# A change to a kernel

A Trainium2 kernel in Tile for eight cores. Each change is traced through the code before it is run; then its result is given, and at the end why.

## The inputs

From the reference program:

~~~python
D_MODEL = 1024
BATCH = 1
SEQ = 512
DEPTH = 2
GRID_W = 64
CTX_LEN = 256
HEAD_DIM = 64
MIX_WIDTH = D_MODEL
ATT_WIDTH = MIX_WIDTH // 2
RET_WIDTH = MIX_WIDTH // 4
FOURIER_WIDTH = MIX_WIDTH - ATT_WIDTH - RET_WIDTH
ATT_Q_HEADS = ATT_WIDTH // HEAD_DIM
ATT_KV_HEADS = ATT_Q_HEADS // 4
ATT_GROUP = ATT_Q_HEADS // ATT_KV_HEADS
KV_WIDTH = ATT_KV_HEADS * HEAD_DIM
WINDOW = 128
BLOCK = 128
RET_HEADS = RET_WIDTH // HEAD_DIM
RET_CHUNK = 128
FOURIER_GROUPS = 4
FOURIER_DIM = FOURIER_WIDTH // FOURIER_GROUPS
PROJ_SIZES = (ATT_WIDTH, KV_WIDTH, KV_WIDTH, RET_WIDTH, RET_WIDTH, RET_WIDTH, RET_WIDTH, RET_WIDTH, FOURIER_WIDTH)
PROJ_WIDTH = ATT_WIDTH + 2 * KV_WIDTH + 5 * RET_WIDTH + FOURIER_WIDTH
D_FF = 4 * D_MODEL
N_MOD = 6
ROPE_BASE = 10000.0
EPS = 1e-6
NEG_INF = -1e30
kernel_name = 'hybrid_parallel_heads_dit_block'
_drawn_inputs = setup_float32
def setup_float32(seed: int = 0) -> dict:
    key = jax.random.key(0)
    ks = jax.random.split(key, 20)
    f32 = jnp.float32
    def nrm(k, shape, scale):
        return jax.random.normal(k, shape, f32) * scale
    base_logit = jnp.asarray(np.log(2.0 ** (5 + np.arange(RET_HEADS)) - 1.0), f32)
    return {
        'x': nrm(ks[0], (BATCH, SEQ, D_MODEL), 1.0),
        'c': nrm(ks[1], (BATCH, D_MODEL), 1.0),
        'ctx': nrm(ks[2], (BATCH, CTX_LEN, D_MODEL), 1.0),
        'c_ctx': nrm(ks[3], (D_MODEL,), 1.0),
        'w_mod': nrm(ks[4], (DEPTH, D_MODEL, N_MOD * D_MODEL), 0.5 * D_MODEL ** -0.5),
        'b_mod': nrm(ks[5], (DEPTH, N_MOD * D_MODEL), 0.01),
        'norm1_g': 1.0 + nrm(ks[6], (DEPTH, D_MODEL), 0.01),
        'norm2_g': 1.0 + nrm(ks[7], (DEPTH, D_MODEL), 0.01),
        'w_in': nrm(ks[8], (DEPTH, D_MODEL, PROJ_WIDTH), D_MODEL ** -0.5),
        'w_out': nrm(ks[9], (DEPTH, MIX_WIDTH, D_MODEL), MIX_WIDTH ** -0.5),
        'q_norm_g': 1.0 + nrm(ks[10], (DEPTH, HEAD_DIM), 0.01),
        'k_norm_g': 1.0 + nrm(ks[11], (DEPTH, HEAD_DIM), 0.01),
        'attn_sink': nrm(ks[12], (DEPTH, ATT_Q_HEADS), 0.5),
        'ret_decay_logit': base_logit[None, None, :] + nrm(ks[13], (DEPTH, 2, RET_HEADS), 0.1),
        'ret_gn_g': 1.0 + nrm(ks[14], (DEPTH, RET_WIDTH), 0.01),
        'fourier_w': nrm(ks[15], (DEPTH, FOURIER_GROUPS, FOURIER_DIM, FOURIER_DIM), FOURIER_DIM ** -0.5),
        'w_ff1': nrm(ks[16], (DEPTH, D_MODEL, D_FF), D_MODEL ** -0.5),
        'w_ff2': nrm(ks[17], (DEPTH, D_FF, D_MODEL), D_FF ** -0.5),
    }
def setup_float32(seed=0):
    import zlib
    import numpy as np
    out = dict(_drawn_inputs(seed))
    spreads = {}
    factors = {'norm1_g': 8.0,
     'norm2_g': 8.0,
     'q_norm_g': 8.0,
     'k_norm_g': 8.0,
     'attn_sink': 8.0,
     'ret_gn_g': 8.0}
    for name, (base, spread) in spreads.items():
        noise = np.random.default_rng([zlib.crc32(name.encode()), seed]).standard_normal(out[name].shape)
        drawn = base * np.exp(spread * noise) if base else spread * noise
        out[name] = jnp.asarray(drawn.astype(out[name].dtype))
    for name, factor in factors.items():
        out[name] = (out[name] * factor).astype(out[name].dtype)
    return out
def setup_inputs():
    return {k: jnp.asarray(v).astype(jnp.bfloat16) for k, v in setup_float32(0).items()}
~~~

## The kernel

This version passes the check below. Parts that the changes do not touch are left out, as marked.

~~~python
import contextlib
import numpy as np
import ml_dtypes
import concourse.bass as bass
from concourse import mybir
ACT = mybir.ActivationFunctionType
OP = mybir.AluOpType
AX = mybir.AxisListType
BF = mybir.dt.bfloat16
F32 = mybir.dt.float32
ALL = ("core_a", "core_b", "hbm")
GROUPS = [list(range(8))]
# ... lines 13 to 61 left out
    big[1, 512:640] = 1.0
    def dft(n):
        a = 2 * np.pi * (np.outer(np.arange(n), np.arange(n)) % n) / n
        return np.cos(a) / np.sqrt(n), np.sin(a) / np.sqrt(n)
    lc, ls = dft(512)
    xc, xs = dft(256)
    dc, ds = dft(64)
    fl = np.stack([lc.reshape(4, 128, 512), ls.reshape(4, 128, 512)], 0).transpose(2, 0, 1, 3).reshape(128, -1)
    fx = np.stack([xc.reshape(2, 128, 256), xs.reshape(2, 128, 256)], 0).transpose(2, 0, 1, 3).reshape(128, -1)
    fd = np.concatenate([dc, -ds], 1)
    b = ml_dtypes.bfloat16
    return dict(
        rope=rope.astype(np.float32),
        dec=dec.astype(np.float32),
        big=big.astype(b),
        fl=fl.astype(b),
        fx=fx.astype(b),
        fd=fd.astype(b),
    )
# ... lines 81 to 99 stand in the diff
            for it in insts:
                tc.add_manual_dep(
                    dma.ins,
                    it.ins.name,
                    mybir.DependencyInfo(mybir.DependencyClass.Sync, mybir.DependencyReason.DATA),
                    reason="pace loads",
                )
    def bcast(ap, shape):
        return ap.to_broadcast(shape)
    with contextlib.ExitStack() as es:
        cp = es.enter_context(tc.sbuf_pool(name="consts", bufs=1))
        wp = es.enter_context(tc.sbuf_pool(name="weights", bufs=1))
        ap_ = es.enter_context(tc.sbuf_pool(name="acts", bufs=1))
        sp2 = es.enter_context(tc.sbuf_pool(name="small", bufs=2))
        up = es.enter_context(tc.sbuf_pool(name="uni", bufs=1))
        u2 = es.enter_context(tc.sbuf_pool(name="uni2", bufs=1))
        pm = es.enter_context(tc.psum_pool(name="pm", bufs=3))
        pv_ = es.enter_context(tc.psum_pool(name="pv", bufs=1))
        pb = es.enter_context(tc.psum_pool(name="pb", bufs=2))
        def mm_tile():
            return pm.tile([128, 512], F32, name="mm")
# ... lines 121 to 124 left out
        at = es.enter_context(tc.sbuf_pool(name="at", bufs=1))
# ... lines 126 to 128 left out
        S.dma_start(out=cvec[:, 0:1], in_=ins["c"].rearrange("b p -> p b"))
        S.dma_start(out=cvec[:, 1:2], in_=ins["c_ctx"].rearrange("(p b) -> p b", b=1))
# ... lines 131 to 134 left out
        ident = big[:, 0:128]
# ... lines 136 to 139 left out
        xloads = [SP.dma_start(out=xt[:, 2 * j : 2 * j + 2, :], in_=xl[:, 2 * j : 2 * j + 2, :]) for j in range(2)]
        vecs = cp.tile([128, 128], BF, name="vecs")
        S.dma_start(out=vecs[0:96, :], in_=ins["b_mod"].rearrange("l (a p) -> (l a) p", p=128))
        S.dma_start(out=vecs[96:112, :], in_=ins["norm1_g"].rearrange("l (a p) -> (l a) p", p=128))
        S.dma_start(out=vecs[112:128, :], in_=ins["norm2_g"].rearrange("l (a p) -> (l a) p", p=128))
        rope = cp.tile([128, 4, 4, 64], F32, name="rope")
        xloads.append(0)
        xloads[2] = SP.dma_start(out=rope[:].rearrange("p a b c -> p (a b c)"), in_=tabs["rope"][:, :])
# ... lines 148 to 179 left out
            t, o = (wmC, b) if l else ((wmA, b) if b < 16 else (wmB, b - 16))
            return t[:, 128 * o : 128 * o + 128]
        ones = cp.tile([128, 128], BF, name="ones")
        V.memset(ones[:], 1.0 / 1024)
        epst = cp.tile([128, 1], F32, name="epst")
        V.memset(epst[:], EPS)
        eps64 = cp.tile([128, 1], F32, name="eps64")
        V.memset(eps64[:], 64 * EPS)
        one1 = cp.tile([128, 1], F32, name="one1")
        V.memset(one1[:], 1.0)
        def exchange(*xs):
            with tc.collective(replica_groups=GROUPS, shared_outs=[x[0] for x in xs], sems=len(xs)) as cc:
                incs = []
                for sem, (dst, src, kw) in zip(cc.sems, xs):
                    incs.append(cc.remote_dma_broadcast_einops(dst, src, remote_sem=sem, **kw))
                for sem, inc, x in zip(cc.sems, incs, xs):
                    cc.wait_inc(sem, inc, acquire=[x[0]])
        AG = dict(repeat="R p f -> S p R f")
# ... lines 198 to 203 stand in the diff
                T.matmul(ps[:], lhsT=ident, rhs=rhs, start=True, stop=True)
        wsend = up.tile([128, 8, 512], BF, name="wsend0", offset=16384)
        win = wp.tile([128, 8, 512], BF, name="win")
        def spread_win(wloc, wsend, engs):
            def grp(ap, d):
                n = ap.shape[1] // 64
                return bcast(ap.rearrange("p (h e) -> p h e", e=64).unsqueeze(2), [128, n, d, 64])
            def out4(c, d):
                return wsend[:, :, c : c + 64].rearrange("p (h d) e -> p h d e", d=d)
            ops = [
                (out4(256, 4), grp(wloc[:, 512:640], 4)),
                (out4(384, 4), grp(wloc[:, 640:768], 4)),
                (wsend[:, :, 0:64], wloc[:, 0:512].rearrange("p (h e) -> p h e", e=64)),
                (out4(64, 2), grp(wloc[:, 768:1024], 2)),
                (out4(320, 2), grp(wloc[:, 1024:1280], 2)),
                (out4(448, 2), grp(wloc[:, 1280:1536], 2)),
                (out4(128, 2), wloc[:, 1536:2048].rearrange("p (d h e) -> p h d e", d=2, h=4)),
                (out4(192, 2), grp(wloc[:, 2048:2304], 2)),
            ]
            r = []
            for i, (o, a) in enumerate(ops):
                e = engs[i % len(engs)]
                r.append((e.copy if e is S else e.tensor_copy)(o, a))
            return r
        spread_win(wloc, wsend, [V])
        ce = cp.tile([128, 2], F32, name="ce")
        sc = cp.tile([128, 2], BF, name="sc")
        S.activation(ce[:], cvec[:], ACT.Exp, scale=-1.0)
        V.tensor_scalar(ce[:], ce[:], 1e30, 1.0, OP.min, OP.add)
        V.reciprocal(ce[:], ce[:])
        V.tensor_tensor(sc[:], ce[:], cvec[:], OP.mult)
        mod = cp.tile([128, 2, 48, 2], F32, name="mod")
        modp0 = cp.tile([128, 32], F32, name="modp0")
# ... lines 237 to 250 stand in the diff
        ssx = cp.tile([128, 6], F32, name="ssx")
        rix = cp.tile([128, 6], F32, name="rix")
        xsq = u2.tile([128, 1024], BF, name="xsq", offset=12288)
        vt_ps = mm_tile()
        vtp = vt_ps[:].bitcast(BF)[:, 0:128]
        T.transpose(vtp, vecs[:], ident)
        vt = cp.tile([128, 128], F32, name="vt")
        V.tensor_copy(vt[:], vtp)
        bmod = vt[:, 0:96].rearrange("p (l b) -> p l b", l=2)
        ng = [vt[:, 96:112].rearrange("p (l b) -> p l b", l=2), vt[:, 112:128].rearrange("p (l b) -> p l b", l=2)]
        def load_x(t0, gate=None):
            for t in (t0, t0 + 1):
                S.activation(xsq[:], xt[:, t, :], ACT.Square, accum_out=ssx[:, t : t + 1])
            S.activation(rix[:, t0 : t0 + 2], ssx[:, t0 : t0 + 2], ACT.Ln, scale=1.0 / 1024, bias=epst[:])
            S.activation(rix[:, t0 : t0 + 2], rix[:, t0 : t0 + 2], ACT.Exp, scale=-0.5)
            for t in (t0, t0 + 1):
# ... lines 267 to 278 stand in the diff
        gain = cp.tile([128, 2, 2, 2, 8], F32, name="gain")
        def make_gain(l, n):
            for s in range(2):
# ... lines 282 to 287 stand in the diff
        def fold_gain(l, engs, streams=(1, 0)):
            r = []
            for s in streams:
                for k in range(8):
                    r.append(engs[s].tensor_scalar(ws[s][:, k, :], win[:, k, :], gain[:, l, 0, s, k : k + 1], None, OP.mult))
            return r
        def fold_shift(l):
            V.tensor_copy(shb[:], mod[:, l, 0:8, :])
            ps = mm_tile()
# ... lines 297 to 303 stand in the diff
            for h in range(2):
                ps = mm_tile()
                pt = ps[:].bitcast(BF)
                for j in range(4):
                    T.transpose(pt[:, 96 * j : 96 * j + 96], xtok[:, 128 * (4 * h + j) : 128 * (4 * h + j) + 128], ident[0:96, 0:96])
                S.copy(xT[:, 4 * h : 4 * h + 4, :].rearrange("p a b -> p (a b)"), pt[:, 0:384])
        GC = cp.tile([128, 5, 2, 128], F32, name="GC")
        GS = cp.tile([128, 4, 2, 128], F32, name="GS")
        def rope_tables(l, eng, gate):
            r = []
            for i in range(2):
                r.append(eng.tensor_copy(GC[:, 4, i, 0:64], qkg8[:, l, i, :]))
                if l == 0:
                    r.append(eng.memset(GC[:, 4, i, 64:128], 1.0 if i == 0 else 0.125))
            for i in range(2):
                g = bcast(qkg8[:, l, i, :].unsqueeze(1), [128, 4, 64])
                r.append(eng.tensor_tensor(GC[:, 0:4, i, 0:64], rope[:, 0, :, :], g, OP.mult))
                r.append(eng.tensor_tensor(GS[:, :, i, 0:64], rope[:, 1, :, :], g, OP.mult))
            if l == 0:
                for i in range(2):
                    mul = 1.0 if i == 0 else 0.125
                    r.append(eng.tensor_scalar(GC[:, 0:4, i, 64:128], rope[:, 2, :, :], mul, None, OP.mult))
                    r.append(eng.tensor_scalar(GS[:, :, i, 64:128], rope[:, 3, :, :], mul, None, OP.mult))
            gate_on(r, gate)
        qkg8 = cp.tile([128, 2, 2, 64], F32, name="qkg8")
        gate_on(G.tensor_copy(qkg8[:, :, 0, :], qkg[:, :, 0, :]), m0r)
        gate_on(G.tensor_scalar(qkg8[:, :, 1, :], qkg[:, :, 1, :], 8.0, None, OP.mult), m0r)
        rope_tables(0, G, m0r)
        lg = cp.tile([128, 2], F32, name="lg")
        lt = cp.tile([128, 2], F32, name="lt")
        D = cp.tile([128, 2, 128], F32, name="D")
        xiT = cp.tile([128, 2, 128], BF, name="xiT")
        wco = cp.tile([128, 2, 6, 6], F32, name="wco")
        wcs = cp.tile([128, 2, 32], BF, name="wcs")
        def decay_consts():
            dl = sml[:, 2:4]
# ... lines 340 to 346 stand in the diff
                G.tensor_tensor(D[:, l, :], D[:, l, :], dec[:, 128:256], OP.mult)
                S.activation(xiT[:, l, :], dec[:, 256:384], ACT.Exp, scale=lg[:, l : l + 1])
                w_ = wco[:, l, :, :].rearrange("p s t -> p (s t)")
                S.activation(w_, dec[:, 384:420], ACT.Exp, scale=lg[:, l : l + 1])
                G.tensor_tensor(w_, w_, dec[:, 420:456], OP.mult)
        def fourier_consts():
            for l in range(2):
                ps = mm_tile()
                T.matmul(ps[:, 0:32], lhsT=fd[:], rhs=fw[:, l, :], start=True, stop=True)
                S.copy(wcs[:, l, :].rearrange("p (j q) -> p j q", j=2), ps[:, 0:32].rearrange("p (q j) -> p j q", j=2))
        sq_last = [None]
        def rms(lo, hi):
            w = hi - lo
            sq = ap_.tile([128, 8, w], BF, name=f"sq{w}")
            if w == 64:
                sq_last[0] = sq[:].rearrange("p b f -> p (b f)")
            S.activation(sq[:], xT[:, :, lo:hi], ACT.Square)
            ps = mm_tile()
            for k in range(8):
                T.matmul(ps[:, 0:w], lhsT=ones[:], rhs=sq[:, k, :], start=(k == 0), stop=(k == 7))
# ... lines 367 to 370 left out
        def norm2(l, s, eng):
# ... lines 372 to 374 left out
            eng.tensor_tensor(xg[:], xT[:, :, lo:hi], bcast(gain[:, l, 1, s, :].unsqueeze(2), [128, 8, w]), OP.mult)
# ... lines 376 to 379 left out
            for h in range(nh):
                a = ap_.tile([128, f, w], BF, name=f"a{s}{h}")
                x_ = xg[:, f * h : f * h + f, :]
                eng.tensor_tensor(x_, x_, bcast(ri[:].unsqueeze(1), [128, f, w]), OP.mult)
                eng.tensor_tensor(a[:], x_, bcast(mod[:, l, 24 + f * h : 24 + f * h + f, s].unsqueeze(2), [128, f, w]), OP.add)
                outs_.append(a)
            return outs_
        def resid(l, m, psv, lo, hi, s):
            tmp = u2.tile([128, 8, 96], F32, name="rtmp", offset=0)
            for f0, f1, apv in psv:
                V.tensor_tensor(tmp[:, f0:f1, lo:hi], apv, bcast(mod[:, l, 8 * m + f0 : 8 * m + f1, s].unsqueeze(2), [128, f1 - f0, hi - lo]), OP.mult)
                V.tensor_tensor(xT[:, f0:f1, lo:hi], xT[:, f0:f1, lo:hi], tmp[:, f0:f1, lo:hi], OP.add)
        wout = wp.tile([128, 10, 1024], BF, name="wout")
        wf1 = wp.tile([128, 8, 512], BF, name="wf1")
        wf2 = wp.tile([128, 4, 1024], BF, name="wf2")
        def load_wout(l):
            w = ins["w_out"][l]
            r = []
            for h in range(2):
                r.append(SP.dma_start(out=wout[0:64, 4 * h : 4 * h + 4, :], in_=w[256 * h : 256 * h + 256, :].rearrange("(R p) o -> p R o", p=64)))
            rv = w[512:768, :].rearrange("(h p) o -> p h o", p=64)
            dv = wout[64:128, 0:8, :].rearrange("p (h d) o -> p h d o", d=2)
            for d in range(2):
                r.append(SP.dma_start(out=dv[:, :, d, :], in_=rv))
            r.append(SP.dma_start(out=wout[:, 8:10, :], in_=w[768:1024, :].rearrange("(p j) o -> p j o", j=2)))
# ... lines 405 to 412 left out
        for l in range(2):
# ... lines 414 to 418 left out
            def inproj(t0, mid=None):
                s = 1 if t0 == 4 else 0
                c0 = 256 if (s == 1 and not need_ctx) else 0
                ps = big_tile()
                for k in range(8):
                    if mid is not None and k in mid:
                        mid[k]()
                    for i in range(2):
                        t = t0 + i
                        first = T.matmul(ps[:, 512 * i + c0 : 512 * i + 512], lhsT=aT[:, k, 128 * t : 128 * t + 128], rhs=ws[s][:, k, c0:512], start=(k == 0), stop=False)
                if l == 0 and t0 == 4:
                    fold_shift(0)
                for i in range(2):
                    last = T.matmul(ps[:, 512 * i + c0 : 512 * i + 512], lhsT=sel[s], rhs=biasr[:, c0:512], start=False, stop=True)
                return ps, last
            def post(t0, ps):
                s = 1 if t0 == 4 else 0
                if s == 1 and not need_ctx:
                    n, g0 = 2, 1
                    pv = ps[:].rearrange("p (i c) -> p i c", c=512)[:, :, 256:512]
                    em_o = etm[:, t0 : t0 + 2, 1, :]
                    qk_o = qkr[:, t0 : t0 + 2, 1, :]
                else:
                    n, g0 = 4, 0
                    pv = ps[:].rearrange("p (n c) -> p n c", c=256)
                    em_o = etm[:, t0 : t0 + 2, :, :].rearrange("p i g c -> p (i g) c")
                    qk_o = qkr[:, t0 : t0 + 2, :, :].rearrange("p i g c -> p (i g) c")
                sqk = sp2.tile([128, 4, 64], F32, name="sqk")
                S.activation(sqk[:, 0:n, :], pv[:, :, 0:64], ACT.Square)
                S.copy(em_o, pv[:, :, 128:256])
                rsq = sp2.tile([128, 4], F32, name="rsq")
                V.tensor_reduce(rsq[:, 0:n], sqk[:, 0:n, :], AX.X, OP.add)
# ... lines 451 to 453 left out
                if s == 0:
                    t3 = sp2.tile([128, 4, 128], F32, name="t3")
                    gc = GC[:, t0 : t0 + 2, :, :].rearrange("p i g c -> p (i g) c")
                    gs = GS[:, t0 : t0 + 2, :, :].rearrange("p i g c -> p (i g) c")
# ... lines 458 to 464 left out
                    for h in range(2):
                        G.tensor_tensor(bo[:, :, h, :], b2[:, :, h, :], b3[:, :, 1 - h, :], OP.add)
                    for h in range(2):
                        V.tensor_tensor(a2[:, :, :, h, :], a2[:, :, :, h, :], a3[:, :, :, 1 - h, :], OP.add)
                    V.tensor_tensor(qk_o[:, :, 0:64], t2[:, :, 0:64], bcast(rsq[:].unsqueeze(2), [128, 4, 64]), OP.mult)
                else:
# ... lines 471 to 473 left out
                    G.tensor_copy(qk_o[:, :, 64:128], tv[:, :, 64:128])
                    V.tensor_tensor(qk_o[:, :, 0:64], tv[:, :, 0:64], bcast(rsq[:, 0:n].unsqueeze(2), [128, n, 64]), OP.mult)
            def transp(t0):
                gl = (1,) if (t0 == 4 and not need_ctx) else (0, 1)
                ps = mm_tile()
                pt = ps[:].bitcast(BF)
                for g in gl:
                    for i in range(2):
                        T.transpose(pt[:, 256 * g + 128 * i : 256 * g + 128 * i + 128], qkr[:, t0 + i, g, :], ident)
                g0 = gl[0]
                def copy():
                    V.tensor_copy(qkT[:, g0:2, 128 * t0 : 128 * t0 + 256], pt[:, 256 * g0 : 512].rearrange("p (g c) -> p g c", c=256))
                return copy
# ... lines 487 to 490 left out
            rgt, ut, vtk, rvt = (etm[:, :, g, 64 * h : 64 * h + 64] for g in range(2) for h in range(2))
            rkt = qkr[:, :, 1, 64:128]
            m1 = ap_.tile([128, 8, 96], BF, name="m1")
            fo = ap_.tile([32, 8, 96], BF, name="fo")
            def to_m1(dst, lat_src, ctx_src, cps):
                cps[0](dst[:, :, 0:64], lat_src.rearrange("p (S f) -> p S f", S=8))
                if need_ctx:
                    cps[1](dst[:, :, 64:96], ctx_src.rearrange("p (S f) -> p S f", S=8))
            z = u2.tile([128, 768], BF, name="z", offset=0)
            fps = {}
            def fourier_lat(t0):
                if t0 == 0:
                    fps[0] = mm_tile()
                ps = fps[0]
                for t in (t0, t0 + 1):
                    for c in range(2):
                        T.matmul(ps[64 * c : 64 * c + 64, :], lhsT=ut[:, t, :], rhs=fl[:, c, t, :], start=(t == 0), stop=(t == 3))
            def fourier_z():
# ... lines 509 to 516 stand in the diff
                pl = mm_tile()
                T.matmul(pl[0:32, 0:512], lhsT=wcs[:, l, :], rhs=z[:, 0:512], start=True, stop=True)
                if need_ctx:
                    pc = mm_tile()
                    T.matmul(pc[0:32, 0:256], lhsT=wcs[:, l, :], rhs=z[:, 512:768], start=True, stop=True)
                def copies():
                    S.copy(fo[:, :, 0:64], pl[0:32, :].rearrange("p (S f) -> p S f", S=8))
                    if need_ctx:
                        S.copy(fo[:, :, 64:96], pc[0:32, 0:256].rearrange("p (S f) -> p S f", S=8))
                return copies
            vz = u2.tile([128, 28, 64], BF, name="vz", offset=1536)
            A = u2.tile([128, 6, 128], BF, name="A", offset=5120)
            rqx = u2.tile([128, 6, 128], BF, name="rqx", offset=6656)
            stb = u2.tile([128, 6, 64], BF, name="stb", offset=8192)
            gg = u2.tile([128, 6, 64], F32, name="gg", offset=8960)
            ge = u2.tile([128, 6, 64], F32, name="ge", offset=10496)
            osq = u2.tile([128, 6, 64], F32, name="osq", offset=12032)
            yb = u2.tile([128, 6, 64], BF, name="yb", offset=13568)
            rvc = u2.tile([128, 6, 64], BF, name="rvc", offset=14336)
            rvm = sp2.tile([128, 6], F32, name="rvm")
            tx = NT
            def ret_center(s0, ns):
                V.tensor_reduce(rvm[:, s0 : s0 + ns], rvt[:, s0 : s0 + ns, :], AX.X, OP.add)
                V.scalar_tensor_tensor(rvc[:, s0 : s0 + ns, :], bcast(rvm[:, s0 : s0 + ns].unsqueeze(2), [128, ns, 64]), -1.0 / 64, rvt[:, s0 : s0 + ns, :], OP.mult, OP.add)
            def ret_vz(eng, s0, ns):
                nt = tx if s0 == 4 else 4
                o = 0 if s0 == 4 else 12 + 4 * s0
                eng.tensor_tensor(
                    vz[:, o : o + ns * nt, :].rearrange("p (s t) e -> p s t e", s=ns),
                    bcast(rvc[:, s0 : s0 + ns, :].unsqueeze(2), [128, ns, nt, 64]),
                    bcast(wco[:, l, s0 : s0 + ns, 0:nt].unsqueeze(3), [128, ns, nt, 64]),
                    OP.mult,
                )
            def ret_states():
                ps = mm_tile()
                for i, s_ in enumerate((4, 5)):
                    T.matmul(ps[64:128, 0 : 64 * tx], lhsT=rkt[:, s_, :], rhs=vz[:, tx * i : tx * i + tx, :].rearrange("p t e -> p (t e)"), start=(i == 0), stop=(i == 1))
                for s_ in range(4):
                    T.matmul(ps[64:128, 0:256], lhsT=rkt[:, s_, :], rhs=vz[:, 12 + 4 * s_ : 16 + 4 * s_, :].rearrange("p t e -> p (t e)"), start=False, stop=(s_ == 3), skip_group_check=True)
                S.copy(stb[64:128, 0:tx, :].rearrange("p t e -> p (t e)"), ps[64:128, 0 : 64 * tx])
            def ret_scores(t0, t1, later=False):
                ps = mm_tile()
                for t in range(t0, t1):
                    T.matmul(ps[:, 128 * (t - t0) : 128 * (t - t0) + 128], lhsT=qkT[64:128, 1, 128 * t : 128 * t + 128], rhs=qkT[64:128, 0, 128 * t : 128 * t + 128], start=True, stop=True)
                n = t1 - t0
                def decay():
                    V.tensor_tensor(A[:, t0:t1, :], ps[:, 0 : 128 * n].rearrange("p (t i) -> p t i", t=n), bcast(D[:, l, :].unsqueeze(1), [128, n, 128]), OP.mult)
                if not later:
                    decay()
                G.tensor_tensor(
                    rqx[64:128, t0:t1, :],
                    qkT[64:128, 0, 128 * t0 : 128 * t1].rearrange("p (t i) -> p t i", t=n),
                    bcast(xiT[64:128, l, :].unsqueeze(1), [64, n, 128]),
                    OP.mult,
                )
                return decay
            def ret_gate1():
                S.activation(ge[:, 0:NT, :], rgt[:, 0:NT, :], ACT.Exp, scale=-1.0)
                V.tensor_scalar(ge[:, 0:NT, :], ge[:, 0:NT, :], 1e30, 1.0, OP.min, OP.add)
            def ret_gate2():
# ... lines 577 to 579 left out
                G.tensor_tensor(gg[:, 0:NT, :], gsrc, bcast(gng[:, l, :].unsqueeze(1), [128, NT, 64]), OP.mult)
                G.tensor_tensor(gg[:, 0:NT, :], gg[:, 0:NT, :], ge[:, 0:NT, :], OP.mult)
            ro = {}
            def ret_out():
                po = big_tile()
                for t in range(NT):
                    o = po[:, 64 * t : 64 * t + 64]
                    T.matmul(o, lhsT=A[:, t, :], rhs=rvc[:, t, :], start=True, stop=False)
                    T.matmul(o, lhsT=rqx[64:128, t, :], rhs=stb[64:128, t, :], start=False, stop=True)
# ... lines 589 to 592 left out
            def ret_red():
                s2 = ro["s"]
                V.tensor_reduce(s2[:, 0:NT], osq[:, 0:NT, :], AX.X, OP.add)
# ... lines 596 to 600 left out
            def ret_fin():
                pyt = mm_tile()
                pyb = pyt[:].bitcast(BF)
                for t in range(NT):
                    T.transpose(pyb[64:128, 128 * t : 128 * t + 128], yb[:, t, :], ident)
                return lambda: to_m1(m1[64:128], pyb[64:128, 0:512], pyb[64:128, 512:768], [V.tensor_copy, S.copy])
            pav, att = {}, {}
            def att_s(n):
                lat = n < 4
                blocks = [b for b in (n - 1, n, n + 1) if 0 <= b < 4] if lat else []
                if lat:
                    ps, e0 = big_tile(), 512
                    msk = []
                    c0 = 512 - 128 * len(blocks)
                    if n > 0:
                        msk.append((c0, big[:, 128:256]))
                    if n < 3:
                        msk.append((384, big[:, 256:384]))
                    T.matmul(ps[:, c0:512], lhsT=qT(n), rhs=kT(blocks[0], blocks[-1] + 1), start=True, stop=False)
                    for i, (c, mk) in enumerate(msk):
                        T.matmul(ps[:, c : c + 128], lhsT=ident, rhs=mk, start=False, stop=(i == len(msk) - 1))
                else:
                    ps, e0, c0 = mm_tile(), 0, 0
                T.matmul(ps[:, e0 : e0 + 256], lhsT=qT(n), rhs=kT(4, 6), start=True, stop=True)
                T.matmul(ps[:, e0 + 256 : e0 + 257], lhsT=ident, rhs=sml[:, l : l + 1], start=True, stop=True)
                st = dict(ps=ps, c0=c0, wdt=e0 + 257 - c0, kb=blocks + [4, 5])
                att[n] = st
            def att_max(n):
                st = att[n]
                st["nm"] = sp2.tile([128, 1], F32, name="nm")
                V.tensor_reduce(st["nm"][:], st["ps"][:, st["c0"] : st["c0"] + st["wdt"]], AX.X, OP.max, negate=True)
            def att_exp(n):
                st = att[n]
# ... lines 634 to 636 left out
            def att_nrm(n):
                st = att[n]
# ... lines 639 to 641 left out
            def att_x(n):
                st = att[n]
                pst = mm_tile()
                st["pt"] = pst[:].bitcast(BF)
                for i in range(len(st["kb"])):
                    T.transpose(st["pt"][:, 128 * i : 128 * i + 128], st["P"][:, 128 * i : 128 * i + 128], ident)
            def att_c(n, eng):
                st = att[n]
                st["PT"] = sp2.tile([128, 640], BF, name="PT")
                w = 128 * len(st["kb"])
                (eng.copy if eng is S else eng.tensor_copy)(st["PT"][:, 0:w], st["pt"][:, 0:w])
            def att_o(n):
                st = att[n]
                key, off = ("l", 128 * n) if n < 4 else ("c", 128 * (n - 4))
                if key not in pav:
                    pav[key] = pv_.tile([128, 512], F32, name="pav")
                o, kb = pav[key], st["kb"]
                for i, b in enumerate(kb):
                    T.matmul(o[0:64, off : off + 128], lhsT=vtk[:, b, :], rhs=st["PT"][:, 128 * i : 128 * i + 128], start=(i == 0), stop=(i == len(kb) - 1))
            def att_m1(key):
                o = pav[key]
                if key == "c":
                    return S.copy(m1[0:64, :, 64:96], o[0:64, 0:256].rearrange("p (S f) -> p S f", S=8))
                return S.copy(m1[0:64, :, 0:64], o[0:64, :].rearrange("p (S f) -> p S f", S=8))
            def att_soft(n):
                att_max(n)
                att_exp(n)
                att_nrm(n)
            em = ap_.tile([128, 8, 96], BF, name="em")
            ef = ap_.tile([128, 2, 96], BF, name="ef")
            ex_f = (ef[:], fo[:].rearrange("p s f -> p (s f)"), dict(rearrange="R (j q) (S f) -> S (R q) j f", sizes={"q": 16, "S": 8}))
            if l == 0:
                ps0, ip4 = inproj(4)
                load_x(0, fg[-1])
                fourier_consts()
                post(4, ps0)
                load_x(2, fg[-1])
                ps1, _ = inproj(0)
# ... lines 680 to 686 stand in the diff
                def mid():
                    for fn in (att_s, att_max, att_exp, att_nrm):
                        for n in (4, 5):
                            fn(n)
                ps2, inproj_done = inproj(2, {2: mid})
                ret_center(0, 2)
                wloc1 = at.tile([128, 2304], BF, name="wloc1", offset=8192)
                wsend1 = at.tile([128, 8, 512], BF, name="wsend1", offset=0)
                gate_on(load_wout(0), ip4)
# ... lines 696 to 723 stand in the diff
                c0_ = transp(0)
                post(2, ps1)
                c0_()
                ps2, _ = inproj(4)
# ... lines 728 to 777 stand in the diff
            att_c(2, S)
            att_o(2)
            att_x(3)
            ret_y()
            att_c(3, V)
            fin = ret_fin()
            att_o(3)
            done = att_m1("l")
# ... lines 786 to 792 stand in the diff
                exchange(ex_f, (modr1[:], modp1[:], AG), (em[:], m1[:], A2A), (win[:], wsend1[:], A2A))
                mflat = mod[:].rearrange("p l b s -> p (l b s)")[:, 32:192]
                gate_on(V.tensor_reduce(mflat, modr1[:].rearrange("p R f -> p f R"), AX.X, OP.add), done)
                V.tensor_tensor(mod[:, 0, 16:48, :], mod[:, 0, 16:48, :], bcast(bmod[:, 0, 16:48].unsqueeze(2), [128, 32, 2]), OP.add)
                V.tensor_tensor(mod[:, 1, :, :], mod[:, 1, :, :], bcast(bmod[:, 1, :].unsqueeze(2), [128, 48, 2]), OP.add)
                make_gain(0, 1)
                make_gain(1, 0)
                make_gain(1, 1)
            else:
                exchange(ex_f, (em[:], m1[:], A2A))
            w = 96 if need_ctx else 64
            for h in range(2):
                px = mm_tile()
                for ob in range(4):
                    o = px[:, 96 * ob : 96 * ob + w]
                    for k in range(10):
                        rhs = em[:, k, 0:w] if k < 8 else ef[:, k - 8, 0:w]
                        mmw = T.matmul(o, lhsT=wout[:, k, 128 * (4 * h + ob) : 128 * (4 * h + ob) + 128], rhs=rhs, start=(k == 0), stop=(k == 9))
# ... lines 811 to 824 left out
            warm(13, sq_last[0])
# ... lines 826 to 831 left out
            for kh in range(2):
                for kf_ in range(4):
                    o = pf[kf_ // 2][:, 512 * (kf_ % 2) : 512 * (kf_ % 2) + 512]
                    for k in range(4 * kh, 4 * kh + 4):
                        ff1_mm = T.matmul(o, lhsT=wf1[:, k, 128 * kf_ : 128 * kf_ + 128], rhs=eal[kh][:, :, k % 4, :], start=(k == 0), stop=(k == 7))
                    if kh == 1:
                        relu2(o, kf_, 0, 512)
            if l == 0:
                gate_on(load_wout(1), ff1_mm)
                gate_on(fold_gain(1, [V, V], (0, 1)), ff1_mm)
                rope_tables(1, G, ff1_mm)
            def ff2(ob, y, c0, N):
                ps = mm_tile()
                for k in range(4):
                    T.matmul(ps[:, 0:N], lhsT=wf2[:, k, 128 * ob : 128 * ob + 128], rhs=ht[:, k, c0 : c0 + N], start=(k == 0), stop=(k == 3))
                (S.copy if ob % 2 else V.tensor_copy)(y, ps[:, 0:N].rearrange("p (S f) -> p S f", S=8))
            def ysum(ey, nb, wd, lo, hi, s, f0, l=l):
                ps = mm_tile()
                N = nb * wd
                for r in range(8):
                    T.matmul(ps[:, 0:N], lhsT=ident, rhs=ey[:, r, :, :].rearrange("p b f -> p (b f)"), start=(r == 0), stop=(r == 7))
                resid(l, 5, [(f0, f0 + nb, ps[:, 0:N].rearrange("p (b t) -> p b t", b=nb))], lo, hi, s)
            parts = [(0, 4), (4, 8)] if l == 0 else [(0, 4), (4, 6), (6, 8)]
            yl = [up.tile([128, 8, b - a, 64], BF, name=f"yl{a}_{b}", offset=12288 + 1024 * a) for a, b in parts]
            eyl = [up.tile([128, 8, b - a, 64], BF, name=f"eyl{a}_{b}", offset=1024 * a) for a, b in parts]
# ... lines 857 to 860 left out
            if l == 0:
# ... lines 862 to 882 left out
                for kf_ in range(4):
                    ps = mm_tile()
                    for k in range(8):
                        T.matmul(ps[:, 0:256], lhsT=wf1[:, k, 128 * kf_ : 128 * kf_ + 128], rhs=eac[:, :, k, :], start=(k == 0), stop=(k == 7))
# ... lines 887 to 898 left out
                warm(13, xbs[0][:].rearrange("p b f -> p (b f)"))
# ... lines 900 to 906 left out
        for (a, b), ey in zip(parts, eyl):
# ... lines 908 to 911 left out
            ps = mm_tile()
            pt = ps[:].bitcast(BF)
            for i in range(n):
                T.transpose(pt[0:64, 128 * i : 128 * i + 128], xo[:, i, :], ident)
# ... lines 916 to 923 left out
~~~

## The check

Each version is built for the chip and then run in the instruction-level simulator with its race detector on. The run must end, and the outputs must be finite and agree with the reference within bounds. A version can fail by a data race, a semaphore race, a deadlock, NaN or inf, wrong values, a read of memory that it has not written, or a refusal by the build. The simulator fills memory that was never written with NaN and refuses most reads of bytes that still belong to an earlier tile. Tile gives a tile its slot at its first write; tiles of one tag take their slots in the order in which the code first writes them, while other ready work may be reordered; a deadlock over slots is found when the kernel is built. The race detector takes semaphore waits and drains, with what follows from them, as order. Queue order serves between TensorE's matmuls and transposes, except in the row-tile case below; on another engine it does not order a compute instruction's write after an earlier compute instruction's read, whatever the distance. It also counts as data races, when nothing orders them, two engines on one PSUM bank and 32-partition quadrant, reads included; two matmuls from different row tiles of one tiling mode into one bank and quadrant; and two Pool instructions in which different Q7 cores both read or both write the same 16 partitions, the cores being counted from each operand's start partition. A wait on an engine's compute instruction covers its earlier compute instructions. Most reads of SBUF or PSUM bytes last written under another tensor's name are refused, padding included.

## Change 1, to the kernel above

~~~diff
--- before.py
+++ after.py
@@ -81,19 +81,19 @@
 def kernel(tc, ins, outs):
     nc = tc.nc
     SP = nc.sync
-    pinned = [False]
+    pinned = set()
     class Ordered:
-        def __init__(self, eng):
-            self.eng = eng
+        def __init__(self, eng, key):
+            self.eng, self.key = eng, key
         def __getattr__(self, name):
             fn = getattr(self.eng, name)
             def call(*a, **k):
                 r = fn(*a, **k)
-                if pinned[0]:
+                if self.key in pinned:
                     tc.keep_in_program_order(r)
                 return r
             return call
-    V, S, T, G = Ordered(nc.vector), Ordered(nc.scalar), Ordered(nc.tensor), Ordered(nc.gpsimd)
+    V, S, T, G = (Ordered(e, k) for e, k in ((nc.vector, "V"), (nc.scalar, "S"), (nc.tensor, "T"), (nc.gpsimd, "G")))
     tabs = {k: nc.inline_tensor(v, name="tab_" + k) for k, v in _tables().items()}
     def gate_on(dmas, *insts):
         for dma in dmas if isinstance(dmas, (list, tuple)) else [dmas]:
@@ -198,6 +198,11 @@
         A2A = dict(rearrange="R p S f -> S p R f")
         def flat(t):
             return t[:].rearrange("p R b f -> p R (b f)")
+        def fill(n, rhs):
+            ps = pv_.tile([128, 512], F32, name="pav")
+            for _ in range(n):
+                for c in (0, 64):
+                    T.matmul(ps[c : c + 64, :], lhsT=ident[:, c : c + 64], rhs=rhs, start=True, stop=True)
         def warm(n, rhs):
             ps = pv_.tile([128, 512], F32, name="pav")
             for _ in range(n):
@@ -237,14 +242,12 @@
         modr0 = cp.tile([128, 8, 32], F32, name="modr0")
         modp1 = cp.tile([128, 160], F32, name="modp1")
         modr1 = cp.tile([128, 8, 160], F32, name="modr1")
-        def mods(blocks, sb, between=None):
-            ps = mm_tile()
+        def mods(blocks, ps):
             for i, (l, b) in enumerate(blocks):
-                if between is not None and i == len(blocks) // 2:
-                    between()
                 T.matmul(ps[:, 2 * i : 2 * i + 2], lhsT=wmblk(l, b), rhs=sc[:], start=True, stop=True)
-            return (V.tensor_copy if sb is modp0 else S.copy)(sb[:], ps[:, 0 : 2 * len(blocks)])
-        gate_on(xloads, mods([(0, b) for b in range(16)], modp0))
+        mods0_ps = mm_tile()
+        mods([(0, b) for b in range(16)], mods0_ps)
+        gate_on(xloads, V.tensor_copy(modp0[:], mods0_ps[:, 0:32]))
         exchange((win[:], wsend[:], A2A), (modr0[:], modp0[:], AG))
         warm(9, wmA[:, 0:512])
         aT = at.tile([128, 8, 768], BF, name="aT", offset=0)
@@ -267,12 +270,18 @@
                 sx = V.tensor_scalar(xt[:, t, :], xt[:, t, :], rix[:, t : t + 1], None, OP.mult)
                 if gate is not None:
                     gate_on(sx, gate)
+            def copy(t):
                 ps = mm_tile()
                 pt = ps[:].bitcast(BF)
                 for k in range(8):
                     T.transpose(pt[:, 128 * k : 128 * k + 128], xt[:, t, 128 * k : 128 * k + 128], ident)
                 V.tensor_copy(aT[:, :, 128 * t : 128 * t + 128], pt.rearrange("p (k f) -> p k f", k=8))
-        load_x(4)
+            if gate is None:
+                return copy
+            copy(t0)
+            copy(t0 + 1)
+        pinned.add("V")
+        copy4 = load_x(4)
         m0 = mod[:, 0, 0:16, :].rearrange("p b s -> p (b s)")
         m0r = V.tensor_reduce(m0, modr0[:].rearrange("p R f -> p f R"), AX.X, OP.add)
         V.tensor_tensor(mod[:, 0, 0:16, :], mod[:, 0, 0:16, :], bcast(bmod[:, 0, 0:16].unsqueeze(2), [128, 16, 2]), OP.add)
@@ -282,6 +291,7 @@
                 sca = mod[:, l, 24 * n + 8 : 24 * n + 16, s]
                 V.scalar_tensor_tensor(gain[:, l, n, s, :], sca, 1.0, ng[n][:, l, :], OP.add, OP.mult)
         make_gain(0, 0)
+        copy4(4)
         ws = [wp.tile([128, 8, 512], BF, name=f"ws{s}") for s in range(2)]
         shb = cp.tile([128, 8, 2], BF, name="shb")
         biasr = cp.tile([2, 512], BF, name="biasr")
@@ -297,7 +307,9 @@
             for k in range(8):
                 T.matmul(ps[0:2, :], lhsT=shb[:, k, :], rhs=win[:, k, :], start=(k == 0), stop=(k == 7))
             S.copy(biasr[:], ps[0:2, :])
+        copy4(5)
         fg = fold_gain(0, [V, V])
+        pinned.clear()
         gate_on(late + load_wmod_rest(), fg[0])
         xT = cp.tile([128, 8, 96], F32, name="xT")
         def own_x():
@@ -340,7 +352,7 @@
             gate_on(S.activation(lt[:], dl, ACT.Abs), m0r)
             S.activation(lt[:], lt[:], ACT.Exp, scale=-1.0)
             S.activation(lt[:], lt[:], ACT.Ln, bias=one1[:])
-            gate_on(V.tensor_scalar(lg[:], dl, 0.0, None, OP.min), m0r)
+            gate_on(V.tensor_scalar(lg[:], dl, 0.0, None, OP.min), fg[-1])
             V.tensor_tensor(lg[:], lg[:], lt[:], OP.subtract)
             for l in range(2):
                 S.activation(D[:, l, :], dec[:, 0:128], ACT.Exp, scale=lg[:, l : l + 1])
@@ -509,8 +521,8 @@
                 S.copy(z[:, 0:512], fps[0][:])
             def fourier_ctx():
                 ps = mm_tile()
-                for c in range(2):
-                    for t in range(2):
+                for t in range(2):
+                    for c in range(2):
                         T.matmul(ps[64 * c : 64 * c + 64, 0:256], lhsT=ut[:, 4 + t, :], rhs=fx[:, c, t, :], start=(t == 0), stop=(t == 1))
                 S.copy(z[:, 512:768], ps[:, 0:256])
             def fourier2():
@@ -680,7 +692,7 @@
                 ret_center(4, 2)
                 decay_consts()
                 ret_vz(G, 4, 2)
-                pinned[0] = True
+                pinned.update("VSTG")
                 c4_ = transp(4)
                 c4_()
                 post(0, ps1)
@@ -696,28 +708,32 @@
                 gate_on(SP.dma_start(out=wloc1[:], in_=ins["w_in"][1, :, :]), inproj_done)
                 gate_on(load_wf1(0), inproj_done)
                 gate_on(load_wf2(0), inproj_done)
-                transp(0)()
+                c0_ = transp(0)
                 att_x(4)
                 att_x(5)
+                c0_()
                 post(2, ps2)
+                fourier_lat(0)
+                fourier_lat(2)
+                att_s(0)
+                d45 = ret_scores(4, 6, True)
                 att_c(4, S)
                 att_c(5, S)
-                att_s(0)
-                d45 = ret_scores(4, 6, True)
-                def between():
-                    att_o(4)
-                    att_o(5)
-                    att_m1("c")
-                mods([(0, b) for b in range(16, 48)] + [(1, b) for b in range(48)], modp1, between)
-                ret_center(2, 2)
+                fourier_z()
+                fourier_ctx()
+                att_o(4)
+                att_o(5)
+                att_m1("c")
+                mblk = [(0, b) for b in range(16, 48)] + [(1, b) for b in range(48)]
+                mods(mblk[0:24], att[0]["ps"][:, 800:848])
                 d45()
-                ret_vz(G, 0, 4)
-                warm(2, wout[:, 9, 0:512])
                 transp(2)()
                 att_max(0)
+                ret_center(2, 2)
+                ret_vz(G, 0, 4)
             else:
                 ps0, _ = inproj(0, {2: ctx_sum, 6: ctx_norm})
-                pinned[0] = True
+                pinned.update("VSTG")
                 post(0, ps0)
                 natural(1)
                 ps1, inproj_done = inproj(2)
@@ -728,50 +744,54 @@
                 c2_ = transp(2)
                 post(4, ps2)
                 c2_()
+                fourier_lat(0)
                 gate_on([load_wf1(1), load_wf2(1)], inproj_done)
                 G.memset(m1[:, :, 64:96], 0.0)
                 G.memset(fo[:, :, 64:96], 0.0)
-                warm(2, wout[:, 9, 0:512])
-                transp(4)()
+                c4_ = transp(4)
+                fourier_lat(2)
+                ret_center(0, 4)
+                c4_()
                 att_s(0)
-                ret_center(0, 4)
+                fourier_z()
                 ret_center(4, 2)
                 ret_vz(G, 0, 4)
                 ret_vz(G, 4, 2)
                 att_max(0)
             att_exp(0)
+            if l == 0:
+                S.copy(modp1[:, 0:48], att[0]["ps"][:, 800:848])
             att_s(1)
             d04 = ret_scores(0, 4, True)
+            fcopy = fourier2()
             att_max(1)
-            fourier_lat(0)
-            ret_states()
+            ret_gate1()
             att_exp(1)
+            if l == 0:
+                mods(mblk[24:80], att[1]["ps"][:, 800:912])
+                S.copy(modp1[:, 48:160], att[1]["ps"][:, 800:912])
+            fill(2, wout[:, 9, 0:512])
+            d04()
             att_nrm(0)
-            d04()
             att_s(2)
-            fourier_lat(2)
-            fourier_z()
             att_x(0)
+            fcopy()
             att_c(0, S)
             att_nrm(1)
             att_s(3)
             att_x(1)
+            ret_states()
             att_max(2)
             att_exp(2)
             att_max(3)
             att_exp(3)
-            ret_gate1()
             att_c(1, V)
-            if l == 0:
-                fourier_ctx()
-            fcopy = fourier2()
             ret_gate2()
             ret_out()
             att_o(0)
             att_o(1)
             att_nrm(2)
             ret_sq()
-            fcopy()
             att_x(2)
             att_nrm(3)
             ret_red()
@@ -786,7 +806,7 @@
             fin()
             if l == 0:
                 own_x()
-            pinned[0] = False
+            pinned.clear()
             warm(4, wout[:, 9, 0:512])
             if l == 0:
                 gate_on(spread_win(wloc1, wsend1, [V]), done)
~~~

### Trace

1. Hunks in order.
- Pinning becomes a set of keys per engine.
- `fill` is added: the `pav` bank (pool pv), lhsT `ident`, rhs `wout`.
- `mods` now writes a PSUM AP passed in; `mods0_ps` is an mm tile copied to `modp0`.
- `load_x` gets an inner `copy(t)`; V is pinned from `load_x(4)` to `fold_gain`, and `copy4(4)`, `copy4(5)` come later.
- `lg` is gated on `fg[-1]`.
- `fourier_ctx` swaps its loops.
- Layer 0: `transp(0)` is split, Fourier moves earlier, and mods blocks go to columns 800.. of `att[0]["ps"]` and `att[1]["ps"]`.
- Layer 1 and the shared tail: `fourier_*`, `ret_gate1`, `ret_states`, `fcopy`, `d04` move; `fill(2)` is added.
- Pinning is cleared with `pinned.clear()`.

2. Pinning. `pinned.update("VSTG")` adds the four one-letter keys that `Ordered` was given. Early, only V is pinned: two `sx`, the `m0r` reduce, `make_gain(0, 0)`, copy 4, copy 5, 16 fold ops. Could V wait on something behind itself? `m0r` needs the exchange, which needs `modp0` and `spread_win`; both are coded before the pin and neither needs a pinned V op. `make_gain` needs `vt`, copied earlier. `xt` loads are gated on the `modp0` copy, also earlier. No cycle.

3. `load_x`. With `gate` None it returns `copy`; for t0 = 0 and 2 the gate is `fg[-1]`, so both copies run at once. t = 4 and 5 each get a copy before `inproj(4)` reads `aT[:, k, 512:768]`. The mm tiles here are mods0, vt, copy 4, copy 5; the fourth reuses a slot after the V copy of mods0. Closed.

4. `lg` waits for a V fold op instead of `m0r`, which precedes that fold op. Nothing in `fold_gain` reads `lg`. Closed.

5. `fourier_ctx`. Two groups are now open at once in one bank: c=0 on partitions 0-63, c=1 on 64-127. Does the second start clear the first group's bits? The Trainium skill's PSUM page says the region cleared is the bank across only the quadrants written, and that groups in different quadrants are independent. Quadrants 0,1 and 2,3 are disjoint. K is 128, so no second row tile exists.

6. Mods columns. The att tile is two banks wide. `att_s(0)`: blocks 0,1, c0 = 256, local scores 256:512, context 512:768, sink 768:769. First mods call: 24 blocks, columns 800:848; i=0 writes 800:802, i=12 writes 824:826, i=23 writes 846:848. Second: 56 blocks, 800:912, the last 910:912. All lie inside 1024, and within one bank. Does start=True destroy scores in 512:769? The same page says bits are cleared and data kept, and the score groups have stopped. Softmax reads end at column 769, so extra columns do not enter the max.

7. Who fills `modp1`? Copies 0:48 and 48:160, totalling 160. `mblk` has 32 + 48 = 80 entries, split 24 and 56; the order is that of the old list. `modp1` is complete before the `exchange` that sends it, by tile dependencies. `mblk` is used only under l == 0.

8. Bank conflicts on att tiles. T writes mods into `att[0]` before `att_max(0)` (V) and `att_exp(0)` (S), then S copies. For `att[1]`, `att_max(1)` and `att_exp(1)` read first, mods follow, then the S copy. Every pair is within one tile, where same-bank accesses of two engines are serialised. `att_s(2)` reuses the big slot of `att[0]` only after the copy.

9. Big slots, layer 0: ps0 a, ps1 b, ps2 a, att0 b, att1 a, att2 b, att3 a, then `ret_out` b after `att_exp(2)`. T at the second mods call waits on S `att_exp(1)`, which waits on V `att_max(1)`, which waits on `att_s(1)`, ahead of it on T. On V before `att_max(1)` stand `d45`, the `transp(2)` copy, `att_max(0)`, `ret_center(2, 2)`: none needs later T work.

10. mm slots, three, layer 0: transp(4) s0, att_s(4) s1, att_s(5) s2, transp(0) s0, att_x(4) s1, att_x(5) s2. `fps` needs s0: `c0_()` comes before `post(2, ps2)` on V, free. The `d45` tile needs s1: `att_c(4, S)` is behind `post(2)` on S, which needs no `d45`. `fourier_ctx` takes s2 after `att_c(5, S)`. transp(2) takes s0 after `fourier_z`. The d04 tile takes s1 after `d45()`, pl s2 after the ctx copy, pc s0 after the transp(2) copy.

11. Now three tiles are held. Does `att_x(0)` stall? It comes before `fcopy()`, but `d04()` stands ahead of `att_nrm(0)` on V, so s1 frees. V before `d04` has `ret_gate1`, whose input is an S Exp ahead of `att_exp(1)`. `att_x(1)` then takes s2 and `ret_states` s0 after `fcopy`, which S reaches without needing `att_x(1)`. The order holds. Had `d04()` stayed after `att_nrm(0)`, only the V order would differ.

12. Layer 1: transp(0), transp(2) and `fps` take the three slots and transp(4) reuses one after `c0_`; the d04 tile follows `c2_`, pl follows `fourier_z` or `c4_`. `ctx_sum` is ordered earlier; its lines, like lines 811-824, are left out. `fourier_lat(0)` reads `ut` for t 0,1 written by `post(0)`; `fourier_lat(2)` reads t 2,3 from `post(2)`, earlier in the code.

13. `fill`: lhsT [128,64], rhs [128,512], outputs 0:64 and 64:128 of one bank, one row tile. The bank's prior tile, pav "c", is read by `att_m1("c")` ahead; pav "l" begins at `att_o(0)` later. The `wout` load waits only on `ip4` in layer 0. Legal, and never read.

14. Moved reads and sp2 slots. `z` occupies u2 bytes 0:1536, clear of `vz` at 1536. `ge` ends at 12032, below `xsq` at 12288. `P`: P2 reuses P0 after `att_x(0)`, still ahead of `att_exp(2)`. PT: `att_c(0)` needs `att_o(4)` done, which is ahead. `stb` is written before `ret_out`. Placement of wmB and wmC is left out; vz and xsq leave no room for 8192 or 12288 bytes in u2, so moving `z` earlier meets neither there. Pool order around `rqx` and `ret_vz` keeps its sequence, so no new Pool neighbours arise.

15. Forecast: no fault follows from the printed lines. The riskiest access is the second mods call into `att[1]["ps"][:, 800:912]`, closed by `att_exp(1)` standing before it and the S copy before `att_s(3)`; next is slot pressure at `att_x(0)`, closed by `d04()`. A slot deadlock through hidden lines is the remaining doubt. A pass is expected.

Verdict before the run: it passes the check (chance of passing: 82 in 100).

### Result

The version passed the check.

## Why change 1 passed

A near version deadlocked:

~~~text
concourse.bass_interp.DeadlockException: Deadlock detected!
Tile mm_600 (needed by I-601, InstMatmult from kernel.py::91) is waiting for a slot of tag 'mm' (without tag= or offset=, a tile's tag is its name) of pool 'pm' (bufs=3); all of that tag's slots are held by mm_563, mm_566, mm_586.
If the tiles on a line above must be live at the same time, raise bufs= for their tag or give some of them another tag.
Core 0, ins I-602, InstMatmult from kernel.py::91 deadlocked waiting for instruction I-601, InstMatmult from kernel.py::91 to start in instruction I-602
[cut]
~~~

From that version to this one:

~~~diff
--- before.py
+++ after.py
@@ -718,8 +718,8 @@
                 att_s(0)
                 d45 = ret_scores(4, 6, True)
-                fourier_ctx()
                 att_c(4, S)
                 att_c(5, S)
                 fourier_z()
+                fourier_ctx()
                 att_o(4)
                 att_o(5)
~~~

The tightest place is layer 0 after `att_x(5)`. All three `mm` slots (`bufs=3`) are taken: the `att_x(4)` tile, the `att_x(5)` tile and `fps[0]`, which took the slot freed by `c0_()`. The next tile is that of `ret_scores(4, 6, True)`. S releases the three through `att_c(4, S)`, `att_c(5, S)` and the `fourier_z` copy. In this version `att_c(4, S)` is the first of these on pinned S and needs only transposes that T has already passed, so the scores get a slot, and `fourier_ctx()` follows.

In the near version `fourier_ctx()` stands before both `att_c` calls. Its `S.copy(z[:, 512:768], ...)` needs matmuls that T issues after the scores. The scores wait for a slot whose release lies behind that copy on S: a cycle from T to S and back.

The message names no function. The numbering likely gives mm_563 and mm_566 as `att_x(4)` and `att_x(5)` (two transposes each), mm_586 as `fps[0]` (eight matmuls, then four of `att_s(0)`), mm_600 as the scores tile, with I-601 and I-602 its two matmuls.

The deciding rule, that pinned engines keep code order, comes from the code (`keep_in_program_order`); the slot limit comes from the code and the message.

The trace in hindsight. Step 10 decided it: "att_c(4, S) is behind post(2) on S, which needs no d45", and `fourier_ctx` takes its slot after `att_c(5, S)`. The near version breaks exactly that. Step 15 ranked the `att[1]` columns and `att_x(0)` above this place, though step 10 had closed it. Step 2's list of pinned V operations omits the `bmod` add, harmlessly. Among the steps resting on left-out lines are 6 (the columns that `att_exp` reads), 12 (`ctx_sum`), and 14, where "P2 reuses P0" and "leave no room" for wmB and wmC are guesses, since u2 tiles can share offsets at different times. The pass settles the hidden-line slot doubt for the build and simulator; no run on a chip is shown. Step 2's claim that the `xt` loads are gated is shown only for tiles 0 to 3 (`xloads`); the pinned `load_x(4)` reads tiles 4 and 5, whose load is left out. Step 13's prior tile, pav "c", holds for layer 0 only: in layer 1 no printed line writes it, and the last printed tile of that bank before `fill` is a `warm` tile of layer 0, which is never read.

To carry over. When work on pinned engines moves among tiles of one tag, check that each slot's releasing copy comes, on its engine, before any operation that needs a later matmul waiting for that slot.
